# The residual spill (x2) to DRAM between the output projection and the feed-forward block, and its return for the final sum

A Trainium2 kernel in raw Bass, reviewed for correctness before it was run.

## The reference

~~~python
import math
import jax
import jax.numpy as jnp
from jax import lax
import numpy as np
D_MODEL = 2048
BATCH = 1
SEQ = 512
DEPTH = 1
DEC_BATCH = 8
DEC_SEQ = 1
PAST_LEN = 256
PAGE_SIZE = 128
HEAD_DIM = 128
N_HEADS = D_MODEL // 256
N_KV = N_HEADS // 4
GQA_R = N_HEADS // N_KV
D_NSA = N_HEADS * HEAD_DIM
D_GM = D_MODEL // 2
SGU_GROUPS = D_GM // 128
SGU_GW = D_GM // SGU_GROUPS
CHUNK = 128
CMP_LEN = 32
CMP_STRIDE = 16
SEL_LEN = 64
N_SEL = 16
WINDOW = 512
N_BUCKETS = 32
MAX_DIST = 128
D_FF = 4 * D_MODEL
QBLOCK = 128
EPS = 1e-6
NEG = -1e30
FORCE = 1e6
N_IN = 2 * D_GM + D_NSA + 3 * 2 * N_KV * HEAD_DIM + 3 * N_HEADS + 2 * D_MODEL
kernel_name = 'hybrid_gmlp_nsa_decode_step'
def rmsnorm(x, g):
    xf = x.astype(jnp.float32)
    y = xf * lax.rsqrt(jnp.mean(xf * xf, axis=-1, keepdims=True) + EPS)
    return y.astype(x.dtype) * g
def t5_bucket(rel):
    n = jnp.maximum(rel, 0)
    max_exact = N_BUCKETS // 2
    nf = jnp.maximum(n, 1).astype(jnp.float32)
    large = max_exact + (jnp.log(nf / max_exact) / math.log(MAX_DIST / max_exact)
                         * (N_BUCKETS - max_exact)).astype(jnp.int32)
    large = jnp.minimum(large, N_BUCKETS - 1)
    return jnp.where(n < max_exact, n, large)
def masked_softmax(s, mask):
    s = jnp.where(mask, s.astype(jnp.float32), NEG)
    p = jax.nn.softmax(s, axis=-1)
    return jnp.where(mask, p, 0.0)
def split_in(z):
    kvw = 2 * N_KV * HEAD_DIM
    sizes = (2 * D_GM, D_NSA, kvw, kvw, kvw, 3 * N_HEADS, D_MODEL, D_MODEL)
    cuts = [int(c) for c in np.cumsum(sizes)[:-1]]
    return jnp.split(z, cuts, axis=-1)
def project(x, g_mix_norm, w_in, g_sgu, g_q):
    B, T = x.shape[:2]
    z = rmsnorm(x, g_mix_norm) @ w_in
    uv, q, kvc, kvs, kvw, g_nsa, g_a, g_b = split_in(z)
    uv = jax.nn.gelu(uv)
    u = uv[..., :D_GM]
    v = rmsnorm(uv[..., D_GM:], g_sgu)
    q = rmsnorm(q.reshape(B, T, N_KV, GQA_R, HEAD_DIM), g_q) * (HEAD_DIM ** -0.5)
    rows = lambda a: a.reshape(B, T, 2, N_KV, HEAD_DIM)
    gates = jax.nn.sigmoid(g_nsa).reshape(B, T, N_KV, GQA_R, 3)
    return u, v, q, rows(kvc), rows(kvs), rows(kvw), gates, g_a, g_b
def spatial_gate(u, v, w_sgu, b_sgu):
    B, NCH, Tc = v.shape[:3]
    mask = jnp.tril(jnp.ones((Tc, Tc), dtype=bool))
    wm = jnp.where(mask, w_sgu[:, :Tc, :Tc], 0.0)
    vg = v.reshape(B, NCH, Tc, SGU_GROUPS, SGU_GW)
    s = jnp.einsum('gts,bnsgc->bntgc', wm, vg) + b_sgu[:, :Tc].T[:, :, None]
    return u * s.reshape(B, NCH, Tc, D_GM)
def compress(k, w, pos):
    B, L = k.shape[:2]
    r = CMP_LEN // CMP_STRIDE
    n = (L - CMP_LEN) // CMP_STRIDE + 1
    seg = k[:, :(n + r - 1) * CMP_STRIDE].reshape(B, n + r - 1, CMP_STRIDE, N_KV, HEAD_DIM)
    w_seg = w.reshape(r, CMP_STRIDE, HEAD_DIM, HEAD_DIM)
    p_seg = pos.reshape(r, CMP_STRIDE, 1, HEAD_DIM)
    out = jnp.einsum('bnsgd,sde->bnge', seg[:, 0:n] + p_seg[0], w_seg[0])
    for m in range(1, r):
        out = out + jnp.einsum('bnsgd,sde->bnge', seg[:, m:m + n] + p_seg[m], w_seg[m])
    return out
def nsa_keys(kvc, kvs, g_k, pos_cmp_k, w_cmp_k, pos_cmp_v, w_cmp_v):
    kc = rmsnorm(compress(kvc[:, :, 0], w_cmp_k, pos_cmp_k), g_k[0])
    vc = compress(kvc[:, :, 1], w_cmp_v, pos_cmp_v)
    c_end = jnp.arange(kc.shape[1]) * CMP_STRIDE + (CMP_LEN - 1)
    B, L = kvs.shape[:2]
    ns = -(-L // SEL_LEN)
    kvs = jnp.pad(kvs, ((0, 0), (0, ns * SEL_LEN - L), (0, 0), (0, 0), (0, 0)))
    to_blocks = lambda a: jnp.transpose(a.reshape(B, ns, SEL_LEN, N_KV, HEAD_DIM), (0, 3, 1, 2, 4))
    ks = to_blocks(rmsnorm(kvs[:, :, 0], g_k[1]))
    vs = to_blocks(kvs[:, :, 1])
    return kc, vc, c_end, ks, vs
def overlap(nc, ns):
    i = jnp.arange(nc)[:, None] * CMP_STRIDE
    j = jnp.arange(ns)[None, :] * SEL_LEN
    return ((i < j + SEL_LEN) & (i + CMP_LEN > j)).astype(jnp.float32)
def nsa_block(q, q_pos, gates, kc, vc, c_end, ks, vs, kw, vw, kw_pos, rel_bias):
    B, Tq = q.shape[:2]
    bt = rel_bias.reshape(N_BUCKETS, N_KV, GQA_R)
    rel_c = q_pos[:, None] - c_end[None, :]
    bias_c = jnp.transpose(bt[t5_bucket(rel_c)], (2, 3, 0, 1))
    s_c = jnp.einsum('btgrd,bcgd->bgrtc', q, kc) + bias_c
    p_c = masked_softmax(s_c, rel_c >= 0)
    o_c = jnp.einsum('bgrtc,bcgd->btgrd', p_c.astype(vc.dtype), vc)
    ns = ks.shape[2]
    n_pick = min(N_SEL, ns)
    imp = jnp.einsum('bgrtc,cj->bgtj', p_c, overlap(kc.shape[1], ns))
    blk = jnp.arange(ns)[None, :]
    cur = (q_pos // SEL_LEN)[:, None]
    forced = (blk == 0) | (blk == cur) | (blk == cur - 1)
    eligible = blk * SEL_LEN <= q_pos[:, None]
    imp = jnp.where(forced, FORCE, jnp.where(eligible, imp, -1.0))
    _, idx = lax.top_k(imp, n_pick)
    bi = jnp.arange(B)[:, None, None, None]
    gi = jnp.arange(N_KV)[None, :, None, None]
    k_sel = ks[bi, gi, idx]
    v_sel = vs[bi, gi, idx]
    k_pos = idx[..., None] * SEL_LEN + jnp.arange(SEL_LEN)
    rel_s = q_pos[None, None, :, None, None] - k_pos
    bias_s = jnp.moveaxis(jnp.transpose(bt, (1, 0, 2))[gi[..., None], t5_bucket(rel_s)], -1, 2)
    s_s = jnp.einsum('btgrd,bgtnsd->bgrtns', q, k_sel) + bias_s
    p_s = masked_softmax(s_s.reshape(B, N_KV, GQA_R, Tq, -1),
                         (rel_s >= 0).reshape(B, N_KV, 1, Tq, -1))
    o_s = jnp.einsum('bgrtk,bgtkd->btgrd', p_s.astype(vs.dtype),
                     v_sel.reshape(B, N_KV, Tq, -1, HEAD_DIM))
    rel_w = q_pos[:, None] - kw_pos[None, :]
    mask_w = (rel_w >= 0) & (rel_w < WINDOW) & (kw_pos[None, :] >= 0)
    bias_w = jnp.transpose(bt[t5_bucket(rel_w)], (2, 3, 0, 1))
    s_w = jnp.einsum('btgrd,bkgd->bgrtk', q, kw) + bias_w
    p_w = masked_softmax(s_w, mask_w)
    o_w = jnp.einsum('bgrtk,bkgd->btgrd', p_w.astype(vw.dtype), vw)
    return gates[..., 0:1] * o_c + gates[..., 1:2] * o_s + gates[..., 2:3] * o_w
def merge_ffn(x, o_a, o_b, g_a, g_b, w_proj_gmlp, w_proj_nsa, w_out, g_mlp_norm, w_up, w_down):
    mix = jax.nn.sigmoid(g_a) * (o_a @ w_proj_gmlp) + jax.nn.sigmoid(g_b) * (o_b @ w_proj_nsa)
    x = x + mix @ w_out
    hm = rmsnorm(x, g_mlp_norm)
    return x + jnp.square(jax.nn.relu(hm @ w_up)) @ w_down
def layer_prompt(x, rel_bias, g_mix_norm, w_in, g_sgu, w_sgu, b_sgu, g_q, g_k, pos_cmp_k, w_cmp_k,
                 pos_cmp_v, w_cmp_v, w_proj_gmlp, w_proj_nsa, w_out, g_mlp_norm, w_up, w_down):
    B, T = x.shape[:2]
    u, v, q, kvc, kvs, kvw, gates, g_a, g_b = project(x, g_mix_norm, w_in, g_sgu, g_q)
    n_ch = T // CHUNK
    o_a = spatial_gate(u.reshape(B, n_ch, CHUNK, D_GM), v.reshape(B, n_ch, CHUNK, D_GM),
                       w_sgu, b_sgu).reshape(B, T, D_GM)
    kc, vc, c_end, ks, vs = nsa_keys(kvc, kvs, g_k, pos_cmp_k, w_cmp_k, pos_cmp_v, w_cmp_v)
    pad = ((0, 0), (WINDOW, 0), (0, 0), (0, 0))
    kw = jnp.pad(rmsnorm(kvw[:, :, 0], g_k[2]), pad)
    vw = jnp.pad(kvw[:, :, 1], pad)
    def query_block(qb):
        t0 = qb * QBLOCK
        cut = lambda a, n: lax.dynamic_slice_in_dim(a, t0, n, axis=1)
        return nsa_block(cut(q, QBLOCK), t0 + jnp.arange(QBLOCK), cut(gates, QBLOCK), kc, vc, c_end,
                         ks, vs, cut(kw, WINDOW + QBLOCK), cut(vw, WINDOW + QBLOCK),
                         t0 - WINDOW + jnp.arange(WINDOW + QBLOCK), rel_bias)
    o_b = lax.map(query_block, jnp.arange(T // QBLOCK))
    o_b = jnp.moveaxis(o_b, 0, 1).reshape(B, T, D_NSA)
    y = merge_ffn(x, o_a, o_b, g_a, g_b, w_proj_gmlp, w_proj_nsa, w_out, g_mlp_norm, w_up, w_down)
    return y, kvc, kvs, kvw[:, T - min(WINDOW, T):], v[:, ((T - 1) // CHUNK) * CHUNK:]
def layer_sample(x, cache_c, cache_s, win_buf, page_table, rel_bias, g_mix_norm, w_in, g_sgu, w_sgu,
                 b_sgu, g_q, g_k, pos_cmp_k, w_cmp_k, pos_cmp_v, w_cmp_v, w_proj_gmlp, w_proj_nsa,
                 w_out, g_mlp_norm, w_up, w_down):
    B, T = x.shape[:2]
    u, v, q, kvc, kvs, kvw, gates, g_a, g_b = project(x, g_mix_norm, w_in, g_sgu, g_q)
    o_a = spatial_gate(u[:, None], v[:, None], w_sgu, b_sgu).reshape(B, T, D_GM)
    gather = lambda cache: cache[page_table].reshape(B, -1, 2, N_KV, HEAD_DIM)
    full_c = jnp.concatenate([gather(cache_c), kvc], axis=1)
    full_s = jnp.concatenate([gather(cache_s), kvs], axis=1)
    kc, vc, c_end, ks, vs = nsa_keys(full_c, full_s, g_k, pos_cmp_k, w_cmp_k, pos_cmp_v, w_cmp_v)
    nb = win_buf.shape[1]
    full_w = jnp.concatenate([win_buf, kvw], axis=1)
    kw = rmsnorm(full_w[:, :, 0], g_k[2])
    vw = full_w[:, :, 1]
    o_b = nsa_block(q, PAST_LEN + jnp.arange(T), gates, kc, vc, c_end, ks, vs, kw, vw,
                    PAST_LEN - nb + jnp.arange(nb + T), rel_bias).reshape(B, T, D_NSA)
    y = merge_ffn(x, o_a, o_b, g_a, g_b, w_proj_gmlp, w_proj_nsa, w_out, g_mlp_norm, w_up, w_down)
    return y, kvc, kvs, full_w[:, nb + T - min(WINDOW, PAST_LEN + T):], v
def setup_inputs(seed: int = 0) -> dict:
    key = jax.random.key(seed)
    ks = jax.random.split(key, 32)
    n_pages = PAST_LEN // PAGE_SIZE
    n_pool = (5 * DEC_BATCH * n_pages) // 4
    win_buf = min(WINDOW, PAST_LEN)
    nrm = lambda k, shape, scale: jax.random.normal(k, shape, jnp.float32) * scale
    gain = lambda k, shape: 1.0 + 0.02 * jax.random.normal(k, shape, jnp.float32)
    page_table = jax.random.permutation(ks[0], n_pool)[:DEC_BATCH * n_pages]
    page_table = page_table.reshape(DEC_BATCH, n_pages).astype(jnp.int32)
    return {
        'x_prompt': nrm(ks[1], (BATCH, SEQ, D_MODEL), 1.0),
        'x_sample': nrm(ks[2], (DEC_BATCH, DEC_SEQ, D_MODEL), 1.0),
        'cache_cmp_kv': nrm(ks[3], (DEPTH, n_pool, PAGE_SIZE, 2, N_KV, HEAD_DIM), 1.0),
        'cache_sel_kv': nrm(ks[4], (DEPTH, n_pool, PAGE_SIZE, 2, N_KV, HEAD_DIM), 1.0),
        'state_win_kv': nrm(ks[5], (DEPTH, DEC_BATCH, win_buf, 2, N_KV, HEAD_DIM), 1.0),
        'page_table': page_table,
        'rel_bias': nrm(ks[6], (N_BUCKETS, N_HEADS), 0.5),
        'g_mix_norm': gain(ks[7], (DEPTH, D_MODEL)),
        'w_in': nrm(ks[8], (DEPTH, D_MODEL, N_IN), D_MODEL ** -0.5),
        'g_sgu': gain(ks[9], (DEPTH, D_GM)),
        'w_sgu': nrm(ks[10], (DEPTH, SGU_GROUPS, CHUNK, CHUNK), 0.5 * CHUNK ** -0.5),
        'b_sgu': 1.0 + nrm(ks[11], (DEPTH, SGU_GROUPS, CHUNK), 0.1),
        'g_q': gain(ks[12], (DEPTH, HEAD_DIM)),
        'g_k': gain(ks[13], (DEPTH, 3, HEAD_DIM)),
        'pos_cmp_k': nrm(ks[14], (DEPTH, CMP_LEN, HEAD_DIM), 0.1),
        'w_cmp_k': nrm(ks[15], (DEPTH, CMP_LEN, HEAD_DIM, HEAD_DIM), (CMP_LEN * HEAD_DIM) ** -0.5),
        'pos_cmp_v': nrm(ks[16], (DEPTH, CMP_LEN, HEAD_DIM), 0.1),
        'w_cmp_v': nrm(ks[17], (DEPTH, CMP_LEN, HEAD_DIM, HEAD_DIM), (CMP_LEN * HEAD_DIM) ** -0.5),
        'w_proj_gmlp': nrm(ks[18], (DEPTH, D_GM, D_MODEL), D_GM ** -0.5),
        'w_proj_nsa': nrm(ks[19], (DEPTH, D_NSA, D_MODEL), D_NSA ** -0.5),
        'w_out': nrm(ks[20], (DEPTH, D_MODEL, D_MODEL), D_MODEL ** -0.5),
        'g_mlp_norm': gain(ks[21], (DEPTH, D_MODEL)),
        'w_up': nrm(ks[22], (DEPTH, D_MODEL, D_FF), D_MODEL ** -0.5),
        'w_down': nrm(ks[23], (DEPTH, D_FF, D_MODEL), D_FF ** -0.5),
    }
def reference(x_prompt, x_sample, cache_cmp_kv, cache_sel_kv, state_win_kv, page_table, rel_bias,
              g_mix_norm, w_in, g_sgu, w_sgu, b_sgu, g_q, g_k, pos_cmp_k, w_cmp_k, pos_cmp_v, w_cmp_v,
              w_proj_gmlp, w_proj_nsa, w_out, g_mlp_norm, w_up, w_down):
    x_p, x_s = x_prompt, x_sample
    outs = [[] for _ in range(8)]
    for l in range(DEPTH):
        lw = (g_mix_norm[l], w_in[l], g_sgu[l], w_sgu[l], b_sgu[l], g_q[l], g_k[l], pos_cmp_k[l],
              w_cmp_k[l], pos_cmp_v[l], w_cmp_v[l], w_proj_gmlp[l], w_proj_nsa[l], w_out[l],
              g_mlp_norm[l], w_up[l], w_down[l])
        x_p, pc, ps, pw, pv = layer_prompt(x_p, rel_bias, *lw)
        x_s, sc, ss, sw, sv = layer_sample(x_s, cache_cmp_kv[l], cache_sel_kv[l], state_win_kv[l],
                                           page_table, rel_bias, *lw)
        for lst, a in zip(outs, (pc, ps, pw, pv, sc, ss, sw, sv)):
            lst.append(a)
    p_cmp, p_sel, p_win, p_v, s_cmp, s_sel, s_win, s_v = [jnp.stack(a) for a in outs]
    return (x_p, x_s, p_cmp, p_sel, p_win, p_v, s_cmp, s_sel, s_win, s_v)
_drawn_inputs = setup_inputs
def setup_inputs(seed=0):
    import zlib
    import numpy as np
    out = dict(_drawn_inputs(seed))
    spreads = {}
    factors = {'g_mix_norm': 2.73,
     'g_sgu': 2.832,
     'g_q': 8.0,
     'g_k': 8.0,
     'pos_cmp_k': 8.0,
     'g_mlp_norm': 3.158}
    for name, (base, spread) in spreads.items():
        noise = np.random.default_rng([zlib.crc32(name.encode()), seed]).standard_normal(out[name].shape)
        drawn = base * np.exp(spread * noise) if base else spread * noise
        out[name] = jnp.asarray(drawn.astype(out[name].dtype))
    for name, factor in factors.items():
        out[name] = (out[name] * factor).astype(out[name].dtype)
    return out
~~~

## The kernel before

This version passed the check below.

Parts that the change does not touch are left out, as marked.

~~~python
from contextlib import ExitStack, contextmanager
import numpy as np
import concourse.bass as bass
from concourse import mybir
F32 = mybir.dt.float32
F32R = mybir.dt.float32r
I32 = mybir.dt.int32
ALU = mybir.AluOpType
ACT = mybir.ActivationFunctionType
P = 128
D_MODEL, SEQ, DEC, PAST, PAGE = 2048, 512, 8, 256, 128
HD, NH, NKV, REP = 128, 8, 2, 4
D_GM, GRP, D_FF = 1024, 8, 8192
CMP_LEN, STRIDE = 32, 16
N_POOL = 20
EPS = 1e-6
NEG = -1e30
NB = 32
TOK = SEQ + DEC
HT = TOK // 2
KT = D_MODEL // P
CH = 4
CK = KT // CH
CW = CK * P
MB = D_MODEL // P
NCH = SEQ // P
NPG = PAST // PAGE
U_CMP, U_KV, U_Q, U_VU, U_GATE = 0, 4, 12, 20, 36
U_PROJ = U_GATE + 2 * MB
U_OUT = U_PROJ + MB
U_FF = U_OUT + MB
UNITS = U_FF
G_FF = 4 * P
NG = D_FF // G_FF
KP = KT // 2
BW = KP * P
NP = 7
A_HALF = NP * HT
BLOCKS = 2 * NP + MB // 2
READS = 6 + MB
B11, T4, B21, B22, T1, T3, T2 = range(NP)
TIMES = (B11, B21, T2, T1, T3, B22, T4)
BANKS = ((0, 2, 0, 1, 0, 1, 0), (4, 2, 4, 5, 4, 5, 4))
FRESH = (True, True, False, True, False, False, False)
DOWN_BANKS = (6, 2, 0, 4)
DOWN_SLOT = (1, 2, 0, 3)
HI_RING = (0, 1, 2) * 6 + (1, 0, 1, 2)
HI_LAST = tuple(max([e for e in range(i) if HI_RING[e] == HI_RING[i]]
                    or [e - BLOCKS for e in range(BLOCKS) if HI_RING[e] == HI_RING[i]]) for i in range(BLOCKS))
L_ALL = SEQ + DEC * PAST
W_ALL = L_ALL // STRIDE
KVT_W = L_ALL + CMP_LEN
W_PROMPT = (SEQ - CMP_LEN) // STRIDE + 1
W_SAMPLE = (PAST - CMP_LEN) // STRIDE + 1
W_USED = W_ALL
CJ = 8
NREL = 640
N_GATE = 3 * NH
X_SEL, X_WIN = 32, 64
X_ROWS = X_WIN + 1
# ... lines 61 to 79 left out
def build(nc, t):
    with ExitStack() as ctx:
        def sem(name):
            return ctx.enter_context(nc.semaphore(name))
        def dram(name, shape):
            return nc.dram_tensor(name, shape, F32).ap()
# ... lines 86 to 219 left out
        mm = nc.alloc_psum_tensor("mm", [P, 4, 512], F32)
        aux = nc.alloc_psum_tensor("aux", [P, 4, 512], F32)
# ... lines 222 to 224 left out
        merge_d = dram("merge_d", [2 * MB, P, TOK])
        x2_d = dram("x2_d", [MB, P, TOK])
        r_d = dram("r_d", [P, TOK])
        raw_loaded = [sem(f"raw_loaded{n}") for n in range(4)]
# ... lines 229 to 294 left out
        at_src, at_hi, at_ready = sem("at_src"), sem("at_hi"), sem("at_ready")
        x2_stored = [sem(f"x2_stored{n}") for n in range(2)]
        x2_back = [sem(f"x2_back{n}") for n in range(MB // 2)]
        r_made, r_stored, r_back = sem("r_made"), sem("r_stored"), sem("r_back")
# ... lines 299 to 335 left out
        def source(i):
# ... lines 337 to 339 left out
            return w_sum[:, :] if b in (2, 5) else w_raw[:, (0, 1, None, 2, 0, None, 3)[b], :]
        def x2_of(j, p):
            if type(j) is int and j == KP - 1:
                return (x2_14, x2_15)[p][:, :]
            return x_home[:, j, p * TOK:(p + 1) * TOK]
        GATE_OF = (1, 2, 0)
        CONSTS = 16 * 3
# ... lines 347 to 753 left out
        def _(act):
# ... lines 755 to 912 left out
            def operands_hi(j):
                act.wait_ge(at_src, 5 * j + 5)
                for p in range(2):
                    act.wait_ge(x2_stored[p], 16 * j + 16)
                act.wait_ge(x2_squared, 2 * j + 2)
                run(at_t[:, j, 0:A_HALF], ops[:, :, :].rearrange("p a b -> p (a b)"), ACT.Copy).then_inc(at_hi, 1)
# ... lines 919 to 978 left out
            for p in range(2):
                act.wait_ge(x2_stored[p], 16 * (MB // 2))
            ff_group(0, True)
            with act.Fori(1, NG - 1) as g:
# ... lines 983 to 987 left out
        def _(dve):
# ... lines 989 to 1001 left out
            def mean(n, count, w=None):
                dve.wait_ge(summed, n + 1)
                dst, src = (halves(na[:, :]), aux[:, 0:2, 0:HT]) if w is None else (na[:, 0:w], aux[:, 0, 0:w])
                dve.tensor_scalar(dst, src, 1.0 / count, EPS, ALU.mult, ALU.add).then_inc(norm_base, 1)
            def newton(n, dst, w=TOK):
                dve.wait_ge(norm_guess, n + 1)
                steps.did(dve.scalar_tensor_tensor(nq[:, 0:w], nq[:, 0:w], -0.5, na[:, 0:w], ALU.mult, ALU.mult))
                steps.did(dve.scalar_tensor_tensor(dst, nq[:, 0:w], 1.5, nr[:, 0:w], ALU.add, ALU.mult))
            def scale_out(u, dst):
                dve.wait_ge(chunk_done, CH * num(u) + CH)
# ... lines 1012 to 1073 left out
            def compressed(kv, dst, made):
                dve.wait_ge(cmp_used, (kv + 1) * CMP_LEN // CJ)
                src = aux[:, 2 + kv, 0:NKV * (W_ALL + 1)].rearrange("p (g w) -> p g w", g=NKV)
                steps.did(dve.tensor_copy(vs_tmp[:, kv:kv + 1], src[:, 0, W_ALL:W_ALL + 1]))
                dve.tensor_scalar(dst[:, :, :], src[:, :, 0:W_USED], vs_tmp[:, kv:kv + 1], None, ALU.add
                                  ).then_inc(made, 1)
            def gates_in():
# ... lines 1081 to 1083 left out
            def gates_added():
                dve.wait_ge(gates_turned, 1)
                parts = aux[:, 3, 0:2 * N_GATE * (NCH + 1)].rearrange("p (t n) -> p t n", n=2 * N_GATE)
                steps.did(dve.tensor_copy(gz[:, :, :], parts[:, :, 0:N_GATE]))
                dve.tensor_tensor(gz[:, :, :], gz[:, :, :], parts[:, :, N_GATE:2 * N_GATE], ALU.add
                                  ).then_inc(gz_made, 1)
            def gates_out():
                dve.wait_ge(gz_tanh, 1)
                dve.tensor_scalar(gates[:, :, :], gz[:, :, :], 0.5, 0.5, ALU.mult, ALU.add).then_inc(gates_made, 1)
            def key_windows_norm():
                newton(N_NORM_C, nr[:, 0:NKV * W_USED], NKV * W_USED)
# ... lines 1095 to 1128 left out
            def smp_norms(b):
                dve.wait_ge(keys_loaded, 48 * b + 48)
                for n in range(4):
                    for g in range(NKV):
                        k = stage[:, n, g * HD:(g + 1) * HD]
                        last = dve.tensor_tensor_reduce(junk[:, 2 * n + g, :], k, k, 1.0, 0.0, ALU.mult, ALU.add,
                                                        k_ss[:, 2 * n + g:2 * n + g + 1])
                steps.did(last)
                dve.tensor_scalar(k_a, k_ss, 1.0 / HD, EPS, ALU.mult, ALU.add).then_inc(smp_base, 1)
            def smp_scale_keys(b):
                dve.wait_ge(smp_guess, b + 1)
                steps.did(dve.tensor_tensor(k_q, k_r, k_r, ALU.mult))
                steps.did(dve.scalar_tensor_tensor(k_q, k_q, -0.5, k_a, ALU.mult, ALU.mult))
                steps.did(dve.scalar_tensor_tensor(k_rs, k_q, 1.5, k_r, ALU.add, ALU.mult))
                for n in range(4):
                    for g in range(NKV):
# ... lines 1145 to 1162 left out
            def smp_softmax(b):
# ... lines 1164 to 1167 left out
                for n, (s_, bias, w) in enumerate(((aux[0:NH, 2, 0:PAST + 1], r, PAST + 1),
                                                   (aux[0:NH, 3, 0:PAST + 1], r, PAST + 1),
                                                   (aux[0:NH, 2, 300:300 + W_SAMPLE], rc, W_SAMPLE))):
                    last = dve.tensor_tensor_reduce(sp[:, n, 0:w], s_, bias, 1.0, -3e38, ALU.add, ALU.max,
                                                    mx[0:NH, n:n + 1])
                steps.did(last)
# ... lines 1174 to 1227 left out
            def smp_gating():
                dve.wait_ge(v_normed, 1)
                dve.wait_ge(gm_loaded, 32)
                for g in range(GRP):
                    last = dve.tensor_scalar(na[:, DEC * g:DEC * (g + 1)], v_t[:, g, SEQ:TOK], w00[:, g:g + 1],
                                             b_bc[:, g, 0:1], ALU.mult, ALU.add)
                steps.did(last)
                steps.did(dve.tensor_tensor(u_t[:, :, SEQ:TOK], u_t[:, :, SEQ:TOK],
                                            na[:, 0:DEC * GRP].rearrange("p (g b) -> p g b", g=GRP), ALU.mult))
            def softmax(h, a, i):
# ... lines 1238 to 1244 left out
                for n, (x, s_, bias) in enumerate((
                        (p_s[:, 0:w], aux[:, 0, 0:w], toep[:, o:SEQ]),
                        (p_w[:, 0:w], aux[:, 1, 0:w], toep[:, o:SEQ]),
                        (p_c[:, 0:seen(i)], aux[:, 2, 0:seen(i)], toep[:, oc:oc + STRIDE * (seen(i) - 1) + 1:STRIDE]))):
                    last = dve.tensor_tensor_reduce(x, s_, bias, 1.0, -3e38, ALU.add, ALU.max, mx[:, n:n + 1])
                steps.did(last)
                dve.tensor_scalar(mn, mx, -1.0, -0.1 * NEG, ALU.mult, ALU.min).then_inc(s_max, 1)
# ... lines 1252 to 1259 left out
            def group(h, i):
# ... lines 1261 to 1264 left out
                if i == 3:
                    dve.wait_ge(aux3_made, 6 * h + 5)
                    dve.tensor_tensor(na[:, 0:SEQ].rearrange("p (k t) -> p k t", k=NCH),
                                      aux[:, 3, :].rearrange("p (k t) -> p k t", k=NCH),
                                      b_bc[:, bass.ds(h, 1), :].to_broadcast([P, NCH, P]), ALU.add
                                      ).then_inc(aux3_read, 1)
                    dve.wait_ge(aux3_read, 6 * h + 5)
# ... lines 1272 to 1311 left out
            with dve.Fori(0, MB // 2) as i:
                for p in range(2):
# ... lines 1314 to 1323 left out
                    dve.wait_ge(mm_read, 2 * n - U_PROJ + 2)
                    dve.tensor_tensor(cm[:, :], ca[:, :], cb[:, :], ALU.add).then_inc(act_src, 1)
                    dve.wait_ge(act_src, m + 1)
                    dve.wait_ge(act_hi, 2 * KT + m + 1)
                    dve.tensor_tensor(b_lo[:, m, :], cm[:, :], b_hi[:, m, :].bitcast(F32), ALU.subtract
                                      ).then_inc(b_ready, 1)
            def scale(j, p, n, dst):
                dve.wait_ge(mm_read, U_OUT + MB + 2 * j + p + 1)
                dve.tensor_scalar(dst[:, 2 * p:2 * p + 2, :], halves(x2_of(j, p)), g_mlp[:, bass.ds(2 * j + p, 1)], None,
                                  ALU.mult).then_inc(at_src, 1)
            def operands(j, dst):
# ... lines 1335 to 1348 left out
            def x2_sum(i, p):
                u = (U_OUT // 2 + i, p)
                dve.wait_ge(x_in_loaded[p], 16 * i + 16)
                dve.wait_ge(chunk_done, CH * num(u) + CH)
                dve.tensor_tensor(halves(x2_of(i, p)), pair(p), halves(x2_of(i, p)), ALU.add).then_inc(mm_read, 1)
            for p in range(2):
                beside((U_OUT // 2, p))
# ... lines 1356 to 1368 left out
            def w_sums(g, r, n):
# ... lines 1370 to 1378 left out
                if n == 2:
                    dve.tensor_tensor(a21, a21, a22, ALU.add).then_inc(ff_sum, 1)
                if n == 3:
                    dve.wait_ge(ff_sum, 8 * g + 4 * r + 2)
                    dve.tensor_tensor(w_sum[:, :], a12, w_sum[:, :], ALU.subtract).then_inc(ff_sum, 1)
            def c_in(g, r, n):
                dst = (c_out[r][0][:, 0:HT], c_out[r][1][:, HT:TOK], c_out[r][0][:, HT:TOK])[n]
                dve.wait_ge(ff_used, BLOCKS * g + NP * r + (2, 5, 6)[n])
                dve.wait_ge(ff_copied, 8 * g + 4 * r + (1, 3, 2)[n])
                dve.tensor_tensor(dst, bank(BANKS[r][(1, 4, 5)[n]]), (p1_c, p5_c, u2_c)[n][:, :], ALU.add
                                  ).then_inc(ff_read, 1)
            def hidden(g, n):
# ... lines 1391 to 1399 left out
            def y_in(g, u, first=False):
# ... lines 1401 to 1407 left out
                else:
                    dve.tensor_tensor(y, down_banks(u), y, ALU.add).then_inc(ff_read, 1)
            def y_out(u):
                y = y_acc[:, u, :]
# ... lines 1412 to 1415 left out
                if u % 2 == 0:
                    dve.wait_ge(x2_back[u // 2], 16)
                dve.tensor_tensor(y, y, x_back[:, u, :], ALU.add).then_inc(y_done, 1)
            def x2_base():
                dve.wait_ge(summed, N_NORM_X2 + 1)
                dve.tensor_scalar(halves(y_acc[:, 0, :]), aux[:, 0:2, 0:HT], 1.0 / D_MODEL, EPS, ALU.mult, ALU.add
                                  ).then_inc(norm_base, 1)
            def x2_scale():
                base, r, q, r2 = (y_acc[:, n, :] for n in range(4))
                dve.wait_ge(norm_guess, N_NORM_X2 + 1)
                steps.did(dve.scalar_tensor_tensor(q, q, -0.5, base, ALU.mult, ALU.mult))
                steps.did(dve.scalar_tensor_tensor(r, q, 1.5, r, ALU.add, ALU.mult))
                dve.tensor_tensor(r2, r, r, ALU.mult).then_inc(r_made, 1)
            def first_pair():
# ... lines 1430 to 1437 left out
                cut = lambda o: at_t[:, KP - 1, o:o + 4 * HT].rearrange("p (a b) -> p a b", b=HT)[:, 0:4:2, :]
                dve.tensor_tensor(cut(A_HALF), ops_15[:, 0:4:2, :], cut(0).bitcast(F32), ALU.subtract
                                  ).then_inc(at_ready, 1)
                operands(KP - 1, ops_15)
                ff_lo_in(0, 2)
                dve.wait_ge(at_hi, KP + 1)
                dve.tensor_tensor(at_t[:, KP - 1, A_HALF + HT:A_HALF + 2 * HT], ops_15[:, 1, :],
                                  at_t[:, KP - 1, HT:2 * HT].bitcast(F32), ALU.subtract)
                dve.tensor_tensor(at_t[:, KP - 1, A_HALF + 3 * HT:2 * A_HALF],
                                  ops_15[:, 3:NP, :].rearrange("p a b -> p (a b)"),
                                  at_t[:, KP - 1, 3 * HT:A_HALF].bitcast(F32), ALU.subtract).then_inc(at_ready, 1)
            def ff_pair(g, r):
                first = type(g) is int and g == 0 and r == 0
                i = NP * r
                if first:
                    first_pair()
                else:
                    ff_lo_in(g, i + 1)
                    w_sums(g, r, 1)
                    if r == 0:
                        y_in(g - 1, MB - 1, type(g) is int and g == 1)
                    else:
                        hidden(g, 0)
                    ff_lo_in(g, i + 2)
                    w_sums(g, r, 2)
                ff_lo_in(g, i + 3)
                w_sums(g, r, 3)
                c_in(g, r, 0)
                ff_lo_in(g, i + 4)
                if first:
                    x2_base()
                if r == 1:
                    hidden(g, 1)
                    hidden_lo(g, 0)
                ff_lo_in(g, i + 5)
                if r == 1:
                    hidden_lo(g, 1)
                ff_lo_in(g, i + 6)
                c_in(g, r, 1)
                ff_lo_in(g, i + 7)
                if r == 0:
                    w_sums(g, 1, 0)
                c_in(g, r, 2)
                if r == 1:
                    hidden(g, 2)
                if first:
                    x2_scale()
            def ff_group(g, final=False):
                first = type(g) is int and g == 0
                ff_pair(g, 0)
                ff_pair(g, 1)
                hidden(g, 3)
                hidden_lo(g, 2)
                hidden_lo(g, 3)
                for k in range(MB // 2):
                    if k < MB // 2 - 1:
                        ff_lo_in(g, 2 * NP + k + 1)
                    elif not final:
                        ff_lo_in(g + 1, 0)
                        w_sums(g + 1, 0, 0)
                    for u in (2 * k - 1, 2 * k):
                        if u >= 0:
                            y_in(g, u, first)
                            if final:
                                y_out(u)
            ff_group(0)
            ff_group(1)
            with dve.Fori(2, NG - 1) as g:
                ff_group(g)
            ff_group(NG - 1, True)
            y_in(NG - 1, MB - 1)
            y_out(MB - 1)
        @block.gpsimd
        def _(pool):
            steps = Steps(pool, pool_step)
            pool.memset(small[:, 173:174], 0.0).then_inc(cell_set, 1)
            pool.wait_ge(cell_set, 1)
            pool.dma_start(oh[:, :], t["one_hot"]).then_inc(consts_loaded, 16)
            pool.dma_start(rb[0:NB, :], t["rel_bias"]).then_inc(consts_loaded, 16)
            pool.dma_start(w00, t["w_00"].to_broadcast([P, GRP])).then_inc(consts_loaded, 16)
            pool.dma_start(table[:, :], t["table"]).then_inc(table_loaded, 16)
            steps.did(pool.memset(rb[NB:NB + 1, :], NEG))
            steps.did(pool.memset(ident[:, :], 0.0))
            steps.did(pool.affine_select(out=ident[:, :], in_=ident[:, :], compare_op=ALU.not_equal, fill=1.0,
                                         base=0, pattern=[[-1, P]], channel_multiplier=1))
            pool.memset(ones[:, :], 1.0).then_inc(consts_set, 1)
            pool.wait_ge(consts_set, 1)
            steps.did(pool.memset(acc_v[:, :], 0.0))
            for n in range(KT // 2):
                pool.wait_ge(x_squared, n + 1)
                pool.wait_ge(x_added, n)
                pool.tensor_tensor(acc_v[:, :], acc_v[:, :], z[:, 0, :], ALU.add).then_inc(x_added, 1)
            steps.did(pool.memset(minus_half, -0.5))
            steps.did(pool.memset(vx_t[:, :, :], 0.0))
            steps.did(pool.memset(vc_p[:, :, :], 0.0))
            pool.memset(qm[:, :, :], 0.0).then_inc(consts_set, 1)
            def load_w_cmp(n):
                pool.dma_start(w_cmp[:, n % 2, :, :], t["w_cmp"][n]).then_inc(cmp_loaded[n % 2], 16)
            def load_pages(h, p):
                for k in range(NPG):
                    page = pool.value_load(table[0:1, bass.ds(NPG * h + k, 1)], min_val=0, max_val=N_POOL - 1)
                    pool.dma_start(pages[:, p, k, :], t["cache_cmp"][page]).then_inc(page_loaded[p], 16)
            pool.wait_ge(table_loaded, 16)
            load_pages(0, 0)
            load_pages(1, 1)
            pool.wait_ge(a_ready, KT)
            pool.wait_ge(summed, 1)
            for s in range(4):
                pool.dma_start(kv_t[:, s, :, W_ALL:W_ALL + 2], t["pos"][s // NKV]).then_inc(pos_loaded, 16)
            for n in range(U_KV):
                pool.wait_ge(z_made, n + 1)
                pool.tensor_copy(kv_t[:, n, :, 0:SEQ // STRIDE],
                                 z[:, n % 2, 0:SEQ].rearrange("p (w j) -> p j w", j=STRIDE)).then_inc(z_copied, 1)
            pool.wait_ge(z_copied, 1)
            steps.did(pool.memset(acc_v[:, :], 0.0))
            pool.wait_ge(rel_done, 1)
            pool.dma_start(rel_d, rel_row[:, :]).then_inc(rel_stored, 16)
            pool.wait_ge(rel_stored, 16)
            pool.dma_start(toep_d, bass.AP(tensor=rel_d.tensor, offset=P - 1,
                                           ap=[[NREL, NH], [-1, P], [1, SEQ]])).then_inc(toep_stored, 16)
            load_w_cmp(0)
            load_w_cmp(1)
            with pool.Fori(1, DEC // 2) as i:
                for p in range(2):
                    pool.wait_ge(page_turned, 2 * (2 * i + p - 2) + 2)
                    load_pages(2 * i + p, p)
            pool.wait_ge(page_turned, NPG * DEC)
            pool.dma_start(wg_raw[:, :, :], t["w_gates"]).then_inc(wg_loaded, 16)
            def load_keys(b):
                load_stage(b, 0, keys_loaded)
            def load_values(b):
                load_stage(b, 1, values_loaded)
            def load_stage(b, kv, loaded):
                cut = slice(kv * NKV * HD, (kv + 1) * NKV * HD)
                for k in range(NPG):
                    page = pool.value_load(table[0:1, bass.ds(NPG * b + k, 1)], min_val=0, max_val=N_POOL - 1)
                    pool.dma_start(stage[:, k, cut], t["cache_sel"][page][:, cut]).then_inc(loaded, 16)
                pool.dma_start(stage[:, 2:4, cut], t["state"][b].rearrange("(c p) n -> p c n", c=2)[:, :, cut]
                               ).then_inc(loaded, 16)
            for n in range(2, 2 * CMP_LEN // CJ):
                pool.wait_ge(cmp_used, n - 1)
                load_w_cmp(n)
                if n == 2 * CMP_LEN // CJ - 2:
                    pool.wait_ge(gates_made, 1)
                    pool.dma_start(gate_d, gates[P - DEC:P, NCH, :]).then_inc(gate_stored, 16)
                    pool.wait_ge(gate_stored, 16)
                    pool.dma_start(gs_row, gate_d.rearrange("b (h j) -> h b j", h=NH)).then_inc(gate_loaded, 16)
                    load_keys(0)
            def smp_pair(b, ahead):
                pool.wait_ge(smp_out, b)
                load_values(b)
                pool.wait_ge(smp_base, b + 1)
                pool.tensor_tensor(k_r, k_a, minus_half, ALU.pow).then_inc(smp_guess, 1)
                if ahead:
                    pool.wait_ge(smp_kturned, 2 * b + 2)
                    load_keys(b + 1)
                pool.wait_ge(z_read, 2 * b + 1)
                pool.wait_ge(v_acc, b)
                steps.did(pool.tensor_tensor(sq[:, :], v_t[:, b, :], v_t[:, b, :], ALU.mult))
                pool.tensor_tensor(acc_v[:, :], acc_v[:, :], sq[:, :], ALU.add).then_inc(v_acc, 1)
            with steps.loop(0, DEC - 1, 1) as b:
                smp_pair(b, True)
            smp_pair(DEC - 1, False)
            pool.wait_ge(smp_read, DEC)
            pool.memset(pt_cmp[:, :], 0.0).then_inc(pads_set, 1)
            pool.dma_start(wm[:, :, :], t["w_mix"]).then_inc(gm_loaded, 16)
            pool.dma_start(b_bc[:, :, :].rearrange("p g t -> p (g t)"), t["b_mix"].to_broadcast([P, GRP * P])
                           ).then_inc(gm_loaded, 16)
            pool.wait_ge(gm_loaded, 32)
            pool.affine_select(out=wm[:, :, :], in_=wm[:, :, :], compare_op=ALU.is_ge, fill=0.0, base=0,
                               pattern=[[0, GRP], [1, P]], channel_multiplier=-1).then_inc(w_masked, 1)
            pool.wait_ge(v_normed, 1)
            pool.dma_start(t["v_t"], v_t[:, :, SEQ - P:TOK]).then_inc(v_stored, 16)
            pool.dma_start(t["win"], t["state"]).then_inc(win_stored, 16)
            with steps.loop(0, MB, 2) as m:
                for p in range(2):
                    pool.wait_ge(g_tanh, 2 * m + p + 1)
                    carry(nc.gpsimd)
                    steps.did(pool.tensor_scalar(z[:, p, :], z[:, p, :], 0.5, 0.5, ALU.mult, ALU.add))
                    pool.dma_start(merge_d[2 * m + p], z[:, p, :]).then_inc(g_stored[p], 16)
            pool.wait_ge(aux3_read, 6 * NH)
            pool.wait_ge(v_stored, 16)
            pool.wait_ge(win_stored, 16)
            for p in range(2):
                pool.wait_ge(g_stored[p], 16 * MB)
            with pool.Fori(0, MB // 2) as i:
                for p in range(2):
                    pool.wait_ge(mm_read, U_PROJ + 2 * (2 * i + p) - 2)
                    pool.dma_start(g_in[:, p, :, :], merge_d.rearrange("(m t) p n -> m p t n", t=2)[2 * i + p]
                                   ).then_inc(g_loaded[p], 16)
            pool.wait_ge(mm_read, U_OUT + MB)
            pool.wait_ge(b_ready, MB)
            steps.did(pool.memset(acc_x[:, :], 0.0))
            def x_in(i, p):
                pool.dma_start(x2_of(i, p), t["x_t"][2 * i + p]).then_inc(x_in_loaded[p], 16)
            def x2_spill(i, p):
                m = 2 * i + p
                pool.wait_ge(mm_read, U_OUT + MB + m + 1)
                if not (type(i) is int and i == 0):
                    pool.wait_ge(x2_stored[p], 16 * i)
                pool.dma_start(x2_d[m], x2_of(i, p)).then_inc(x2_stored[p], 16)
                if not (type(i) is int and i == MB // 2 - 1):
                    x_in(i + 1, p)
                if not (type(m) is int and m == 0):
                    pool.wait_ge(x2_squared, m)
                carry(nc.gpsimd)
                steps.did(pool.tensor_tensor(x_sq[:, :], x2_of(i, p), x2_of(i, p), ALU.mult))
                pool.tensor_tensor(acc_x[:, :], acc_x[:, :], x_sq[:, :], ALU.add).then_inc(x2_squared, 1)
            for p in range(2):
                x_in(0, p)
            for p in range(2):
                x2_spill(0, p)
            with steps.loop(1, MB // 2 - 2, 2) as i:
                for p in range(2):
                    x2_spill(i, p)
            for i in range(MB // 2 - 2, MB // 2):
                for p in range(2):
                    x2_spill(i, p)
            pool.wait_ge(r_made, 1)
            pool.dma_start(r_d, y_acc[:, 3, :]).then_inc(r_stored, 16)
            pool.wait_ge(r_stored, 16)
            for p in range(2):
                pool.wait_ge(x2_stored[p], 16 * (MB // 2))
            pool.wait_ge(ff_used, BLOCKS * (NG - 1) + 2 * NP)
            pool.dma_start(x_back[:, MB, :], r_d).then_inc(r_back, 16)
            for n in range(MB // 2):
                pool.dma_start(x_back[:, 2 * n:2 * n + 2, :], x2_d[2 * n:2 * n + 2].rearrange("m p n -> p m n")
                               ).then_inc(x2_back[n], 16)
_INS = ["x_t", "w", "w_ff", "gains", "one_hot", "rel_bias", "w_00", "table", "w_cmp", "pos", "cache_cmp", "cache_sel",
        "state", "w_gates", "w_mix", "b_mix"]
_OUTS = [("y_t", (MB, P, TOK)), ("kv_t", (U_Q, P, TOK)), ("v_t", (P, GRP, P + DEC)), ("win", (DEC, PAST, 512))]
def _layout(a):
    w_in = a["w_in"][0]
    x = np.concatenate([a["x_prompt"][0], a["x_sample"][:, 0]], 0)
    kvw = 2 * NKV * HD
    def blocks(w, rows=KT):
        n = w.shape[1] // P
        return w.reshape(rows, P, n, P).transpose(2, 1, 0, 3).reshape(n, P, rows * P)
    o = 2 * D_GM
    uv, q = blocks(w_in[:, :o]), blocks(w_in[:, o:o + NH * HD])
    o += NH * HD
    kv = [blocks(w_in[:, o + n * kvw:o + (n + 1) * kvw]) for n in range(3)]
    o += 3 * kvw
    w_gates = w_in[:, o:o + N_GATE].reshape(KT, P, N_GATE).transpose(1, 0, 2)
    o += N_GATE
    ga, gb = blocks(w_in[:, o:o + D_MODEL]), blocks(w_in[:, o + D_MODEL:])
    pairs = lambda f, s: np.stack([f, s], 1).reshape(-1, P, KT * P)
    up, down = a["w_up"][0], a["w_down"][0]
    parts = [kv[0], kv[1][[0, 2, 1, 3]], kv[2][[0, 2, 1, 3]], q, pairs(uv[GRP:], uv[:GRP]), pairs(ga, gb),
             np.concatenate([blocks(a["w_proj_gmlp"][0], GRP), blocks(a["w_proj_nsa"][0], NH)], 2),
             blocks(a["w_out"][0])]
    w_up = up.reshape(KP, 2, P, D_FF // P // 2, 2, P).transpose(3, 4, 1, 2, 0, 5).reshape(NG, 8, P, BW)
    w_dn = down.reshape(NG, 4, P, MB // 2, 2, P).transpose(0, 3, 2, 4, 1, 5).reshape(NG, MB // 2, P, BW)
    cols = lambda g: g.reshape(-1, P).T
    rel = SEQ - 1 - np.arange(NREL)
    far = np.maximum(rel, 1).astype(np.float32)
    bucket = NB // 2 + (np.log(far / (NB // 2)) / np.log(128 / (NB // 2)) * (NB // 2)).astype(np.int32)
    bucket = np.where(rel < NB // 2, rel, np.minimum(bucket, NB - 1))
    bucket = np.where(rel < 0, NB, bucket)
    one_hot = (np.arange(NB + 1)[:, None] == bucket[None]).astype(np.float32)
    w_sgu = a["w_sgu"][0]
    w_cmp = np.stack([a["w_cmp_k"][0], a["w_cmp_v"][0]]).reshape(2 * CMP_LEN // CJ, CJ, HD, HD)
    return {
        "x_t": x.T.reshape(KT, P, TOK),
        "w": np.concatenate(parts),
        "w_ff": np.concatenate([w_up, w_dn], 1).reshape(-1, P, BW),
        "gains": np.concatenate([cols(a["g_mix_norm"][0]), cols(a["g_mlp_norm"][0]), cols(a["g_sgu"][0]),
                                 cols(a["g_q"][0]), cols(a["g_k"][0])], 1),
        "one_hot": one_hot,
        "rel_bias": a["rel_bias"],
        "w_00": w_sgu[None, :, 0, 0],
        "table": a["page_table"].reshape(1, DEC * NPG),
        "w_cmp": w_cmp.transpose(0, 2, 1, 3),
        "pos": np.stack([a["pos_cmp_k"][0].T, a["pos_cmp_v"][0].T]).reshape(2, HD, 2, STRIDE).transpose(0, 1, 3, 2),
        "cache_cmp": a["cache_cmp_kv"].reshape(N_POOL, PAGE, kvw),
        "cache_sel": a["cache_sel_kv"].reshape(N_POOL, PAGE, kvw),
        "state": a["state_win_kv"].reshape(DEC, PAST, kvw),
        "w_gates": w_gates,
        "w_mix": w_sgu.transpose(2, 0, 1),
        "b_mix": a["b_sgu"].reshape(1, GRP * P),
    }
def kernel(**inputs):
    import concourse.bacc as bacc
    from concourse.bass_utils import run_bass_kernel_spmd
    nc = bacc.Bacc("TRN2", target_bir_lowering=False, num_devices=1, dynamic_dma_scratch_size=8192)
    arrays = {n: np.ascontiguousarray(x) for n, x in _layout({k: np.asarray(v) for k, v in inputs.items()}).items()}
    t = {n: nc.dram_tensor(f"in_{n}", arrays[n].shape, mybir.dt.from_np(arrays[n].dtype), kind="ExternalInput").ap()
         for n in _INS}
    t |= {n: nc.dram_tensor(f"out_{n}", shape, F32, kind="ExternalOutput").ap() for n, shape in _OUTS}
    build(nc, t)
    r = run_bass_kernel_spmd(nc, [{f"in_{n}": arrays[n] for n in _INS}], core_ids=[0]).results[0]
    y = r["out_y_t"].reshape(D_MODEL, TOK).T
    kv = r["out_kv_t"].transpose(2, 0, 1)
    order = {"cmp": [0, 1, 2, 3], "sel": [4, 6, 5, 7], "win": [8, 10, 9, 11]}
    kv = {n: kv[:, o].reshape(TOK, 2, NKV, HD) for n, o in order.items()}
    v = r["out_v_t"].transpose(2, 1, 0).reshape(P + DEC, D_GM)
    prompt = lambda n: np.ascontiguousarray(kv[n][None, None, :SEQ])
    sample = lambda n: np.ascontiguousarray(kv[n][None, SEQ:, None])
    win = np.concatenate([r["out_win"].reshape(1, DEC, PAST, 2, NKV, HD), sample("win")], 2)
    return (np.ascontiguousarray(y[None, :SEQ]), np.ascontiguousarray(y[SEQ:, None]),
            prompt("cmp"), prompt("sel"), prompt("win"), np.ascontiguousarray(v[None, None, :P]),
            sample("cmp"), sample("sel"), win, np.ascontiguousarray(v[None, P:, None]))
~~~

## The change

After the output projection, VectorE forms x2 = x + mix @ w_out in SBUF, one 128-row block at a time. The Pool queue sends each finished block to the DRAM scratch `x2_d`, so that its SBUF home can be reused for the feed-forward operands. The spill DMA now uses the add-accumulating form. The blocks are loaded again into `x_back` at the end and added to the feed-forward result to give `y_t`.

~~~diff
--- before.py
+++ after.py
@@ -1634,9 +1634,9 @@
                 m = 2 * i + p
                 pool.wait_ge(mm_read, U_OUT + MB + m + 1)
                 if not (type(i) is int and i == 0):
                     pool.wait_ge(x2_stored[p], 16 * i)
-                pool.dma_start(x2_d[m], x2_of(i, p)).then_inc(x2_stored[p], 16)
+                pool.dma_start(x2_d[m], x2_of(i, p), accum_op=ALU.add).then_inc(x2_stored[p], 16)
                 if not (type(i) is int and i == MB // 2 - 1):
                     x_in(i + 1, p)
                 if not (type(m) is int and m == 0):
                     pool.wait_ge(x2_squared, m)
~~~

## The check

The check is the build for the chip, then a run in the instruction-level simulator with its race detector on. The run must end, and the outputs must be finite and agree with the reference within bounds. The ways it can end:

A. it passes
B. a data race: two accesses to the same memory (SBUF, PSUM or DRAM) that nothing orders, a PSUM bank conflict among them
C. a semaphore race: a wait that different increments can meet, or an increment or clear that is not ordered with a wait and can change what the wait sees
D. deadlock or hang: instructions wait on each other for ever, whether the build finds the cycle, the simulator stops, or the run times out
E. NaN or inf turns up in an output or on the way
F. wrong values: finite, but they differ from the reference by more than the check allows
G. a read of memory that was never written or still holds another tile's data, or an access out of bounds
H. the build refuses the kernel: no space, an operand or instruction that the hardware rules do not allow, or a check of the builder such as low-precision accumulation
I. the chip stops the program with an error

## The review, before the run

**What the change does.** `pool.dma_start(x2_d[m], x2_of(i, p), accum_op=ALU.add)` is no longer a plain store. It computes x2_d[m] = x2_d[m] + x2, so the destination becomes an input as well. Everything depends on what `x2_d` holds beforehand.

**Prior contents of x2_d (least trusted).** `x2_d = dram("x2_d", [MB, P, TOK])` is a scratch tensor made by `nc.dram_tensor(name, shape, F32)`. It is not an `ExternalInput`, so the host supplies no data.
- In the shown code only two places use it: this spill and the reload `x2_d[2 * n:2 * n + 2]` into `x_back`.
- No memset or zeroing DMA reaches it. The Pool memsets cover `acc_x`, `acc_v`, `pt_cmp`, `ident` and the like, all on chip.
- The left-out parts were written for a plain store and had no reason to clear it.

Counting writes per row: m = 2i + p. The static calls at i = 0 cover m = 0 and 1, the loop over i = 1..5 covers m = 2..11, and the static tail at i = 6, 7 covers m = 12..15. All 16 rows are hit exactly once. So the accumulate into each row is the first access that row ever gets, and there is never an earlier partial sum to add to.

The simulator fills unwritten memory with NaN, and NaN + x2 is NaN. All 16 × 128 × 520 values of `x2_d` become NaN. On the chip the result would be whatever HBM held, plus x2.

**Where it surfaces.** The feed-forward operands come from `x2_of` in SBUF, as in `scale(j, p, n, dst)`, so the matmuls stay finite. The sum of squares in `x2_spill` also reads `x2_of`, so the norm is finite. The bad data returns through `x_back`, and `dve.tensor_tensor(y, y, x_back[:, u, :], ALU.add)` in `y_out` puts it in every element of `y_t`. Both `x_p` and `x_s` are affected. If the simulator checks values per instruction, it stops earlier, at the first spill or at the reload.

**Semaphores.** Increments are unchanged: `x2_stored[p]` gets 8 × 16 = 128. ACT waits for `16 * (MB // 2)` = 128, and so does Pool before the reload. Inside the loop, `pool.wait_ge(x2_stored[p], 16 * i)` lets one DMA per semaphore be in flight. No wait can be met early and none can starve.

**Races on x2_d.** Accumulating DMAs are hazardous when another access to the same bytes is in flight. Here every row is distinct, and the p = 0 and p = 1 transfers touch different rows. The reload waits for both semaphores to reach 128. Safe.

**Source buffer.** The spill waits for `mm_read` to reach `U_OUT + MB + m + 1`, so the block's sum is complete. `operands_hi` waits for `x2_stored[p]` at `16 * j + 16` before it writes `at_t`. This is unchanged, and the accumulate still signals only when its data has landed.

**Legality.** The Trainium skill's page "DMA: Bandwidth & Descriptors" gives accumulation during DMA to GpSimd only, and this DMA is on the Pool queue. `x2_d` is F32 and the blocks feed plain F32 arithmetic, so no cast is apparent. Each row has 520 elements, below the 2048 element limit. No destination element is named twice within one DMA. A builder restriction on accumulation with a loop-held offset remains a small doubt.

**Numerics if the scratch were zero.** Adding to 0 would reproduce x2, and the change would be invisible. Nothing in the code makes it zero.

**E against G.** The cause is a read of unwritten DRAM. It is most likely seen as NaN, since the fill value is how such reads show.

Chances: A 8%, B 1%, C 1%, D 1%, E 57%, F 4%, G 20%, H 7%, I 1%.

Forecast: E.

## The result

The version produced NaN or inf.

~~~text
NonfiniteError: x2_d has 133120 nan elements, 100%
~~~

## Why

**The fault.** The changed line is `pool.dma_start(x2_d[m], x2_of(i, p), accum_op=ALU.add)`. The plain store set x2_d[m] to x2; the accumulating form sets it to x2_d[m] + x2. The destination has become an input, and nothing in the shown code gives it a starting value.

`x2_d = dram("x2_d", [MB, P, TOK])` is scratch made inside `build`, so the host does not fill it. In the shown code its only writer is this spill, and each of its 16 rows is spilled once: rows 0 and 1 by the static calls, 2 to 11 by the loop over i = 1 to 5, and 12 to 15 by the static tail. Every accumulate therefore lands on a row that was never written. The simulator fills such memory with NaN, and NaN plus a finite x2 is NaN.

**How the message comes about.** One row holds 128 × 520 = 66,560 elements. The message counts 133,120, which is 2 × 66,560 and is called 100%. The whole tensor would be 16 × 66,560 = 1,064,960, and one spill would be 66,560.

Two complete rows match one shown access: the reload `x2_d[2 * n:2 * n + 2].rearrange("m p n -> p m n")` into `x_back`. The size thus points to a reload that reads NaN, not to the spill that made it.

The reload comes late. Pool first waits for both `x2_stored` semaphores at 16 × 8 = 128, and for `ff_used` at `BLOCKS * (NG - 1) + 2 * NP` = 22 × 15 + 14 = 344, which lies in the last feed-forward group. On that reading, the feed-forward phase had reached that point without a reported NaN. This agrees with its operands and the sum of squares reading `x2_of` in SBUF and not `x2_d`. In program order the first reload is n = 0, rows 0 and 1.

**Repair.** No repair run is shown beyond the version before, which has the plain store and passed the check. The smallest repair is to drop the argument:

`pool.dma_start(x2_d[m], x2_of(i, p)).then_inc(x2_stored[p], 16)`

Applied to the version after the change, it restores the version before. It is a real cure, because the store no longer reads its destination. The semaphore increments, the waits and the SBUF source are the same in both versions and have nothing to do with the fault.

Zeroing `x2_d` before the first spill, with a wait for that write, should also give the right values (not run). It would add traffic and gain nothing, since each row receives only one addend.

**What the evidence does not settle.** The message does not name the instruction or the value of n. That the reload raised it is inferred from the element count. On that inference the simulator let all 16 spills pass although they read unwritten rows, and the message does not say why. Some lines are left out, so the absence of any earlier write to `x2_d` is read from the shown code and supported by the NaN, not proved line by line.

## On a chip

Yes, in all likelihood: the Trainium skill's page "DMA: Bandwidth & Descriptors" says that an accumulating DMA reads its destination and writes it later, so x2 would be added to whatever HBM held and the sum would reach `y_t` through `x_back`. What that scratch holds at the start is not shown; the result would be right only if it were zero, or so small that the error stayed within the check's bounds, and no chip run is shown.

## The review in hindsight

The forecast was right. The deciding step was to treat the destination as an input and look for its first writer: "So the accumulate into each row is the first access that row ever gets". Counting the rows over the static head, the loop and the static tail closed the chance that an earlier spill supplied a base value.

The review also saw that the feed-forward path reads `x2_of` in SBUF and would stay finite, so the NaN would return only through `x_back`. The message fits this.

One point was left open that arithmetic could have sharpened. The review allowed a stop "at the first spill or at the reload" without giving the sizes that tell them apart: 66,560 elements for a spill and 133,120 for a reload. Its account of the NaN reaching every element of `y_t` follows from the code, but the printed message stops at `x2_d` and does not show it.

## What to carry to other kernels

When a store becomes an accumulate, its destination becomes an input: find the write that initialises it and the order between the two. For a scratch tensor written once per element, there is no such write, and the accumulate adds to unwritten memory. Compare the element count in a NaN report with the size of each access, because the report may come from a later read and not from the instruction that made the NaN.
